# A change to a kernel

A Trainium2 kernel in raw Bass. Each change is traced through the code before it is run; then its result is given, and at the end why.

## The inputs

From the reference program:

~~~python
D_MODEL = 1024
BATCH = 1
SEQ = 512
DEPTH = 1
N_META = 16
M_HEADS = 4
M_HEAD_DIM = D_MODEL // 8
M_WIDTH = M_HEADS * M_HEAD_DIM
M_CHUNK = 64
CONV_WIDTH = 4
A_HEADS = 8
A_HEAD_DIM = D_MODEL // 16
A_WIDTH = A_HEADS * A_HEAD_DIM
KV_RANK = D_MODEL // 8
IDX_HEADS = 4
IDX_DIM = 64
IDX_SCALE = (IDX_HEADS * IDX_DIM) ** -0.5
TOPK_MAX = 256
Q_BLOCK = 128
REL_BUCKETS = 32
REL_MAX_EXACT = 16
REL_MAX_DIST = 128
N_EXPERTS = 16
N_GROUPS = 4
TOPK_EXPERTS = 2
D_EXPERT = D_MODEL // 2
DN_ALPHA = (2 * DEPTH) ** 0.25
DN_BETA = (8 * DEPTH) ** -0.25
IN_SPLITS = (M_WIDTH, M_WIDTH, M_WIDTH, M_WIDTH, M_HEADS, M_HEADS,
             A_WIDTH, KV_RANK, IDX_HEADS * IDX_DIM, IDX_DIM, IDX_HEADS,
             D_MODEL, D_MODEL)
N_IN = sum(IN_SPLITS)
kernel_name = 'hybrid_mlstm_dsa_moe_deepnorm'
_drawn_inputs = setup_inputs
def setup_inputs(seed: int = 0) -> dict:
    key = jax.random.key(seed)
    ks = jax.random.split(key, 26)
    nrm = lambda k, shape, s: jax.random.normal(k, shape, jnp.float32) * s
    gain = lambda k, shape: 1.0 + nrm(k, shape, 0.02)
    L, D, E = DEPTH, D_MODEL, N_EXPERTS
    b_if = jnp.concatenate([nrm(ks[5], (L, M_HEADS), 0.1),
                            jnp.linspace(3.0, 6.0, M_HEADS)[None] + nrm(ks[6], (L, M_HEADS), 0.1)], axis=-1)
    return {
        'x': nrm(ks[0], (BATCH, SEQ, D), 1.0),
        'meta_tokens': nrm(ks[1], (N_META, D), 1.0),
        'ln_in_g': gain(ks[2], (D,)),
        'ln_in_b': nrm(ks[3], (D,), 0.02),
        'w_in': nrm(ks[4], (L, D, N_IN), D ** -0.5),
        'conv_w': nrm(ks[7], (L, CONV_WIDTH, 2 * M_WIDTH), CONV_WIDTH ** -0.5),
        'b_if': b_if,
        'mnorm_g': gain(ks[8], (L, M_WIDTH)),
        'kv_norm_g': gain(ks[9], (L, KV_RANK)),
        'w_uk': nrm(ks[10], (L, A_HEADS, KV_RANK, A_HEAD_DIM), KV_RANK ** -0.5),
        'w_uv': nrm(ks[11], (L, A_HEADS, KV_RANK, A_HEAD_DIM), KV_RANK ** -0.5),
        'w_branch_m': nrm(ks[12], (L, M_WIDTH, D), M_WIDTH ** -0.5),
        'w_branch_a': nrm(ks[13], (L, A_WIDTH, D), A_WIDTH ** -0.5),
        'w_out': nrm(ks[14], (L, D, D), D ** -0.5 * DN_BETA),
        'ln1_g': gain(ks[15], (L, D)),
        'ln1_b': nrm(ks[16], (L, D), 0.02),
        'w_router': nrm(ks[17], (D, E), D ** -0.5),
        'b_router': nrm(ks[18], (E,), 0.01),
        'w_gate': nrm(ks[19], (L, E, D, D_EXPERT), D ** -0.5),
        'w_up': nrm(ks[20], (L, E, D, D_EXPERT), D ** -0.5),
        'w_down': nrm(ks[21], (L, E, D_EXPERT, D), D_EXPERT ** -0.5 * DN_BETA),
        'ln2_g': gain(ks[22], (L, D)),
        'ln2_b': nrm(ks[23], (L, D), 0.02),
        'rel_bias': nrm(ks[24], (REL_BUCKETS, A_HEADS), 0.2),
    }
def setup_inputs(seed=0):
    import zlib
    import numpy as np
    out = dict(_drawn_inputs(seed))
    spreads = {}
    factors = {'mnorm_g': 4.464, 'kv_norm_g': 4.53, 'ln2_g': 2.823, 'ln2_b': 2.909}
    for name, (base, spread) in spreads.items():
        noise = np.random.default_rng([zlib.crc32(name.encode()), seed]).standard_normal(out[name].shape)
        drawn = base * np.exp(spread * noise) if base else spread * noise
        out[name] = jnp.asarray(drawn.astype(out[name].dtype))
    for name, factor in factors.items():
        out[name] = (out[name] * factor).astype(out[name].dtype)
    return out
~~~

## The kernel

This version passes the check below. Parts that the changes do not touch are left out, as marked.

~~~python
import math
from contextlib import ExitStack
import numpy as np
import concourse.bass as bass
from concourse import mybir
F32 = mybir.dt.float32
F32R = mybir.dt.float32r
F16 = mybir.dt.float16
BF16 = mybir.dt.bfloat16
I32 = mybir.dt.int32
U32 = mybir.dt.uint32
ALU = mybir.AluOpType
ACT = mybir.ActivationFunctionType
AX = mybir.AxisListType
P = 128
D = 1024
KC = D // P
S = 512
TT = S // P
META = 16
T = META + S
MH = 4
MW = MH * P
CONV = 4
AH, AD = 8, 64
R = 128
IH, ID = 4, 64
TOPK = min(256, S // 4)
BUCKETS, MAX_EXACT, MAX_DIST = 32, 16, 128
NE, GROUPS, EG = 16, 4, 4
F = 512
ALPHA = 2 ** 0.25
LN_EPS = 1e-5
RMS_EPS = 1e-6
NEG_MASK = -1e30
NOT_CAUSAL = -3.0e38
TAKEN = -3.3e38
C_QM, C_KM, C_VM, C_OM = 0, 512, 1024, 1536
C_I, C_F, C_QA, C_KV, C_QI, C_KI, C_WI, C_GM, C_GA = 2048, 2052, 2056, 2568, 2696, 2952, 3016, 3020, 4044
UNIT = 2048
RAW, SPL = 3, 2
MR, MSPL = 6, 3
TILES_E = S // P
LISTS = TILES_E * NE
NO_TOKEN = 2 * S
STRIP = T
FX = STRIP + P - 1 + 1
def bucket_of(dist):
    n = np.maximum(dist, 0)
    nf = np.maximum(n, MAX_EXACT).astype(np.float32)
    large = MAX_EXACT + (np.log(nf / np.float32(MAX_EXACT)) / np.float32(math.log(MAX_DIST / MAX_EXACT))
                         * np.float32(BUCKETS - MAX_EXACT)).astype(np.int32)
    return np.where(n < MAX_EXACT, n, np.minimum(large, BUCKETS - 1))
class Chain:
    def __init__(self, eng, sem):
        self.eng, self.sem, self.n = eng, sem, 0
    def __call__(self, ins):
        self.n += 1
        ins.then_inc(self.sem, 1)
        self.eng.wait_ge(self.sem, self.n)
def bcast_rows(ap, n, offset=0):
    return bass.AP(tensor=ap.tensor, offset=ap.offset + offset, ap=[[0, P], [1, n]])
def build(nc, a, onehot, router_const, entries, no_token, out, h_dram, table_dram, h1_dram, list_dram, y_dram):
    w_in = a["w_in"][0].rearrange("(c p) n -> p c n", p=P)
    with ExitStack() as ctx:
        base = 16640
        def at(name, shape, dtype, kb):
            return nc.alloc_sbuf_tensor_at(name, shape, dtype, offset=base + int(kb * 1024))
        def sem(name):
            return ctx.enter_context(nc.semaphore(name))
# ... lines 71 to 74 left out
        def little(name, shape, dtype=F32):
            nonlocal small_at
            n = int(np.prod(shape[1:])) * (2 if dtype in (BF16, F16) else 4)
            t = at(name, shape, dtype, small_at)
            small_at += -(-n // 32) * 32 / 1024
            assert small_at <= 62, small_at
            return t
# ... lines 82 to 90 left out
        mhalf = little("mhalf", [P, TT * MH])
# ... lines 92 to 95 left out
        css = little("css", [P, TT + 1])
        crs = little("crs", [P, TT + 1])
# ... lines 98 to 111 left out
        relb = little("relb", [BUCKETS, AH])
# ... lines 113 to 130 left out
        A0 = 62.0
# ... lines 132 to 135 left out
        v_ext = at("v_ext", [P, TT + 1, MH, P + 1], F32, A0 + 51)
# ... lines 137 to 159 left out
        rows = at("rows", [P, 3, T], F32, A0 + 128)
# ... lines 161 to 168 left out
        o_lat = at("o_lat", [P, AH // 2, P], F32, A0 + 102.5)
        wuv = at("wuv", [P, AH, AD], F32, A0 + 104.5)
        h_aT = at("h_aT", [P, AH // 2, S], F32, A0 + 136.5)
        ftab = at("ftab", [P, 2, FX], F32, A0 + 128)
        oneh = at("oneh", [BUCKETS, FX], F32, A0 + 139.5)
        gT = at("gT", [P, 2 * KC, S], F32, A0 + 69.5)
        hm_hi = at("hm_hi", [P, MH, S], F32R, A0 + 34)
# ... lines 176 to 204 left out
        bank = [ctx.enter_context(nc.psum_tensor(f"bank{i}", [P, 512], F32)) for i in range(4)]
        wide = [ctx.enter_context(nc.psum_tensor(f"wide{i}", [P, 1024], F32)) for i in range(2)]
# ... lines 207 to 233 left out
        table_stored = [sem(f"table_stored{i}") for i in range(2)]
# ... lines 235 to 237 left out
        def proj(c0, n, to=0):
            return (w_in[:, :, c0:c0 + n], to, n)
# ... lines 240 to 243 left out
        U_GATE = len(units)
        for g in range(8):
            units.append([proj(C_GM + 256 * g, 256)])
        U_BR = len(units)
# ... lines 248 to 251 left out
        U_OUT = len(units)
# ... lines 253 to 256 left out
        NU = len(units)
        def unit3(t, slot, u):
            return t[:, slot, :].rearrange("p (c n) -> p c n", c=KC if u < U_BR else 4)
        B_SMALL, B_QI, B_QA, B_KM, B_QM, B_V, B_O, B_QLAT = 0, 1, 3, 7, 11, 15, 19, 23
        B_NUM = B_QLAT + AH
        B_PT = B_NUM + 2 * MH
        B_GATE = B_PT + TT * AH
        B_END = B_GATE + 16
        DOFF = [0, 512, 896, 1152, 1280]
        MOFF = [0, P, 3 * P, 6 * P]
        def last_use(u):
            if u == 0:
                return q["ckv_done"], 1
            if u < U_GATE:
                return q["block_done"], B_QI + 2 * u
            if u < U_BR:
                return q["block_done"], B_GATE + 2 * (u - U_GATE) + 2
            if u < U_OUT:
                return q["ba_done" if (u - U_BR) % 2 else "bm_done"], 4 * ((u - U_BR) // 2 + 1)
            return q["z_part"], TT * (u - U_OUT + 1)
        def expert_unit(e, part):
            if part < 4:
                w = a["w_gate" if part < 2 else "w_up"][0]
                half = w[bass.ds(e, 1), (part % 2) * (D // 2):(part % 2 + 1) * (D // 2), :]
                return half.rearrange("o (k p) n -> p (o k) n", p=P)
            half = a["w_down"][0][bass.ds(e, 1), :, (part % 2) * (D // 2):(part % 2 + 1) * (D // 2)]
            return half.rearrange("o (k p) n -> p (o k) n", p=P)
        block = ctx.enter_context(nc.Block())
        @block.sync
        def _(sp):
# ... lines 287 to 293 left out
            def load(u):
                if u >= RAW:
                    sp.wait_ge(q["lo_ready"], u - RAW + 1)
                for src, to, n in units[u]:
                    sp.dma_start(unit3(raw, u % RAW, u)[:, :, to:to + n], src).then_inc(raw_loaded[u % RAW], 16)
# ... lines 299 to 301 left out
            for i in range(CONV):
                sp.dma_start(cw[:, i, :], a["conv_w"][0, i].rearrange("(b p) -> p b", p=P), allow_slow_non_contiguous=True).then_inc(q["load_late"], 16)
            sp.dma_start(bif[64:68, 0:1], a["b_if"][0, 0:MH].rearrange("(p o) -> p o", o=1)).then_inc(q["load_late"], 16)
            sp.dma_start(bif[96:100, 0:1], a["b_if"][0, MH:2 * MH].rearrange("(p o) -> p o", o=1)).then_inc(q["load_late"], 16)
            sp.dma_start(mng[:, :], a["mnorm_g"][0].rearrange("(b p) -> p b", p=P), allow_slow_non_contiguous=True).then_inc(q["load_late"], 16)
            sp.dma_start(gbc[:, :], bcast_rows(a["ln_in_g"], D)).then_inc(q["load_late"], 16)
            sp.dma_start(bbc[:, :], bcast_rows(a["ln_in_b"], D)).then_inc(q["load_late"], 16)
            sp.dma_start(kvg[:, :], bcast_rows(a["kv_norm_g"], R)).then_inc(q["load_late"], 16)
            load(2)
            for h in range(AH):
                sp.wait_ge(q["table_out"], 2 * h + 2)
                sp.dma_start(table_dram[h], ftab[:, h % 2, :]).then_inc(table_stored[h % 2], 16)
            for i in range(TT):
                sp.wait_ge(q["h_ready"], i + 1)
                sp.dma_start(h_dram[i * P:(i + 1) * P, :], xn[:, i, :]).then_inc(q["h_stored"], 16)
            for u in range(RAW, U_GATE):
                load(u)
                if u == 4:
                    sp.wait_ge(q["hi_x"], KC + 1)
# ... lines 321 to 325 left out
            for stored in table_stored:
                sp.wait_ge(stored, 16 * AH // 2)
            for h in range(AH):
                src = bass.AP(tensor=table_dram.tensor, offset=table_dram.offset + h * P * FX + P - 1,
# ... lines 330 to 347 left out
            def m_load(u, e, part, slot):
                sp.dma_start(m_raw[:, slot, :].rearrange("p (c n) -> p c n", c=4), expert_unit(e, part)).then_inc(m_loaded[slot], 16)
# ... lines 350 to 386 left out
        def _(pool):
# ... lines 388 to 400 left out
            nc.gpsimd.tensor_copy(ident_b[:, :], ident[:, :]).then_inc(q["const_done"], 1)
            pool.wait_ge(q["const_done"], 1)
            for h in range(MH):
                step(nc.gpsimd.tensor_copy(sel_row[64:68, h, :], ident[64:68, 64 + h:65 + h].to_broadcast([MH, P])))
# ... lines 405 to 410 left out
            step(nc.gpsimd.memset(mask[:, 0:P], 0.0))
            step(nc.gpsimd.affine_select(out=mask[:, 0:P], in_=mask[:, 0:P], compare_op=ALU.is_ge, fill=NEG_MASK,
                                         base=0, pattern=[[-1, P]], channel_multiplier=1))
            nc.gpsimd.memset(v_ext[:, :, :, P:P + 1], 1.0).then_inc(q["const_done"], 1)
            pool.wait_ge(q["const_done"], 2)
            for i in range(TT + 1):
                n = P if i < TT else META
                pool.wait_ge(q["var_ready"], i + 1)
                nc.gpsimd.tensor_tensor(rstd[0:n, i:i + 1], mv[0:n, i, 1:2], mhalf[0:n, 0:1], ALU.pow).then_inc(q["rstd_ready"], 1)
                pool.wait_ge(q["rstd_ready"], i + 1)
            pool.wait_ge(q["load_late"], 16 * 10)
# ... lines 422 to 424 left out
                step(nc.gpsimd.tensor_tensor(xn[:, i, :], xn[:, i, :], gbc[:, :], ALU.mult))
                nc.gpsimd.tensor_tensor(xn[:, i, :], xn[:, i, :], bbc[:, :], ALU.add).then_inc(q["h_ready"], 1)
                pool.wait_ge(q["h_ready"], i + 1)
            pool.wait_ge(q["h_stored"], 16 * TT)
            step(nc.gpsimd.memset(pre[:, :, 0:CONV - 1], 0.0))
            for stored in table_stored:
                pool.wait_ge(stored, 16 * AH // 2)
            nc.gpsimd.memset(rows[96:100, 2, :], 0.0).then_inc(q["const_done"], 1)
            pool.wait_ge(q["const_done"], 3)
            pool.wait_ge(q["cvar_ready"], 1)
            nc.gpsimd.tensor_tensor(crs[:, :], css[:, :], mhalf[:, 0:TT + 1], ALU.pow).then_inc(q["crs_ready"], 1)
            pool.wait_ge(q["crs_ready"], 1)
            pool.wait_ge(q["hvar_ready"], 1)
            nc.gpsimd.tensor_tensor(hscl[:, :], hvar[:, :], mhalf[:, :], ALU.pow).then_inc(q["hrs_ready"], 1)
            pool.wait_ge(q["hrs_ready"], 1)
            pool.wait_ge(q["late_consts"], 16 * 8)
            for i in range(TT):
                pool.wait_ge(q["var1_ready"], i + 1)
                nc.gpsimd.tensor_tensor(rstd1[:, i:i + 1], mv1[:, i, 1:2], mhalf[:, 0:1], ALU.pow).then_inc(q["rstd1_ready"], 1)
                pool.wait_ge(q["rstd1_ready"], i + 1)
            for i in range(TT):
# ... lines 446 to 456 left out
            def gather(e, done, sem=None):
                nc.gpsimd.tensor_copy(now_source[:, :], source_row[:, bass.ds(e, 1)]).then_inc(q["pool_move"], 1)
                pool.wait_ge(q["pool_move"], done + 1)
                pool.sem_inc(q["pool_go"], 1)
                pool.indirect_dma_start(xg[:, :], None, h1_dram[:, :], bass.IndirectOffsetOnAxis(ap=now_source[:, 0:1].bitcast(U32), axis=0)).then_inc(sem or q["gathered"], 16)
            def scatter(e, done, sem=None):
                nc.gpsimd.tensor_copy(now_result[:, :], result_row[:, bass.ds(e, 1)]).then_inc(q["pool_move"], 1)
                pool.wait_ge(q["pool_move"], done + 1)
                pool.sem_inc(q["pool_go"], 1)
                pool.indirect_dma_start(y_dram[:, :], bass.IndirectOffsetOnAxis(ap=now_result[:, 0:1].bitcast(U32), axis=0),
                                        ye[:, :], None, bounds_check=2 * S - 1, oob_is_err=False).then_inc(sem or q["scattered"], 16)
            pool.wait_ge(q["z_part"], 4 * TT)
            pool.sem_inc(q["ye_free"], 1)
            gather(0, 0)
            pool.wait_ge(q["xe_done"], 1)
            gather(1, 1)
            for i in range(TT):
                nc.gpsimd.tensor_tensor(h1[:, i, :], h1[:, i, :], alpha[:, 0:1].to_broadcast([P, D]), ALU.mult).then_inc(q["alpha_ready"], 1)
                pool.wait_ge(q["alpha_ready"], i + 1)
            with pool.Fori(1, NE) as e:
                pool.wait_ge(q["xe_done"], e + 1)
                pool.sem_inc(q["pool_go"], 1)
                gather(e + 1, e * 2)
                pool.wait_ge(q["y_out"], e + 1)
                pool.sem_inc(q["pool_go"], 1)
                scatter(e - 1, e * 2 + 1)
                pool.wait_ge(q["scattered"], e * 16)
                pool.sem_inc(q["ye_free"], 1)
            pool.wait_ge(q["y_out"], NE + 1)
            scatter(NE - 1, 2 * NE)
            pool.wait_ge(q["scattered"], 16 * NE)
            over = pool.value_load(most[0:1, 0:1], min_val=0, max_val=S)
            with pool.If(over > P):
# ... lines 490 to 498 left out
            for i in range(TT):
                pool.wait_ge(q["var2_ready"], i + 1)
                nc.gpsimd.tensor_tensor(rstd1[:, i:i + 1], mv1[:, i, 1:2], mhalf[:, 0:1], ALU.pow).then_inc(q["rstd2_ready"], 1)
                pool.wait_ge(q["rstd2_ready"], i + 1)
        def load_total(u):
            return 16 * sum(len(units[j]) for j in range(u % RAW, u + 1, RAW))
        @block.scalar
        def _(act):
            step = Chain(act, q["act_step"])
            def split_hi(u):
                act.wait_ge(raw_loaded[u % RAW], load_total(u))
                if u >= SPL:
                    act.wait_ge(*last_use(u - SPL))
                nc.scalar.activation(w_hi[:, u % SPL, :], raw[:, u % RAW, :], ACT.Copy).then_inc(q["hi_ready"], 1)
            for h in range(AH):
                act.wait_ge(q["table_done"], h + 1)
                if h >= 2:
                    act.wait_ge(table_stored[h % 2], 16 * (h // 2))
                two = (h % 2) * 2
                nc.scalar.activation(ftab[:, h % 2, 0:512], bank[two][:, :], ACT.Copy).then_inc(q["table_out"], 1)
                nc.scalar.activation(ftab[:, h % 2, 512:FX], bank[two + 1][:, 0:FX - 512], ACT.Copy).then_inc(q["table_out"], 1)
            split_hi(0)
            split_hi(1)
            act.wait_ge(q["load_consts"], 16 * 2)
            for c in range(KC):
# ... lines 524 to 528 left out
                act.wait_ge(q["affine_x"], c + 1)
                nc.scalar.activation(hT_hi[:, c, META:T], tmpT[:, c % 2, :], ACT.Copy).then_inc(q["hi_x"], 1)
            act.wait_ge(q["xt_done"], KC + 1)
            for c in range(KC):
                step(nc.scalar.activation(tmpM[:, c, :], bank[2][:, c * META:(c + 1) * META], ACT.Identity,
                                          bias=lnb[:, c:c + 1], scale=lng[:, c:c + 1]))
            nc.scalar.activation(hT_hi[:, :, 0:META], tmpM[:, :, :], ACT.Copy).then_inc(q["hi_x"], 1)
            act.wait_ge(q["block_done"], B_SMALL + 1)
            for stored in table_stored:
                act.wait_ge(stored, 16 * AH // 2)
            step(nc.scalar.activation(kidx2[0:64, :], bank[0][0:64, :], ACT.Copy))
            step(nc.scalar.activation(kidx2[64:128, :], bank[0][0:64, :], ACT.Copy))
            step(nc.scalar.activation(smallT[64:128, 0:META], bank[2][64:128, 0:META], ACT.Copy))
            nc.scalar.activation(smallT[64:128, META:T], bank[0][64:128, :], ACT.Copy).then_inc(q["block_out"], 1)
            act.wait_ge(q["block_out"], 1)
            act.wait_ge(q["load_late"], 16 * 10)
            step(nc.scalar.activation(rows[96:100, 0, :], smallT[96:100, :], ACT.Abs, bias=bif[96:100, 0:1]))
            step(nc.scalar.activation(rows[96:100, 0, :], rows[96:100, 0, :], ACT.Exp, scale=-1.0))
            nc.scalar.activation(rows[96:100, 0, :], rows[96:100, 0, :], ACT.Ln, bias=1.0).then_inc(q["fabs_ready"], 1)
            act.wait_ge(q["ckv_done"], 1)
            act.wait_ge(q["const_done"], 1)
            act.wait_ge(q["h_stored"], 16 * TT)
            for i in range(TT + 1):
# ... lines 552 to 557 left out
            split_hi(2)
            def evac(b, dst, func=ACT.Copy):
                act.wait_ge(q["block_done"], b + 1)
                src = bank[b % 2][:, :]
                if len(dst.shape) == 3:
                    src = bank[b % 2][:, 0:dst.shape[1] * dst.shape[2]].rearrange("p (x y) -> p x y", x=dst.shape[1])
                elif len(dst.shape) == 4:
                    src = src.rearrange("p (x y z) -> p x y z", x=dst.shape[1], y=dst.shape[2])
                nc.scalar.activation(dst, src, func).then_inc(q["block_out"], 1)
            act.wait_ge(q["h_stored"], 16 * TT)
            evac(B_QI, qidxT[:, 0, :])
            evac(B_QI + 1, qidxT[:, 1, :])
            split_hi(3)
            def index_relu(n):
                act.wait_ge(q["idx_done"], n + 1)
                if n:
                    act.wait_ge(q["relu_used"], n)
                for i in range(IH):
                    w = P * (n + 2)
                    nc.scalar.activation(relu[:, i, 0:w], bank[4 + i][:, 0:w], ACT.Relu).then_inc(q["relu_ready"], 1)
            def conv_in(i):
                b = B_KM + i
                if i >= 2:
                    act.wait_ge(q["conv_done"], i - 1)
                else:
                    act.wait_ge(q["const_done"], 3)
                evac(b, pre[:, i % 2, CONV - 1 + META:])
                act.wait_ge(q["meta_done"], i // 2 + 1)
                nc.scalar.activation(pre[:, i % 2, CONV - 1:CONV - 1 + META], bank[2][:, 32 + META * i:32 + META * (i + 1)],
                                     ACT.Copy).then_inc(q["meta_out"], 1)
            def silu(i):
                act.wait_ge(q["conv_done"], i + 1)
                dst = (kT if i < MH else qT)[:, i % MH, :]
                nc.scalar.activation(dst, cacc[:, i % 2, :], ACT.Silu).then_inc(q["silu_done"], 1)
            index_relu(0)
            evac(B_QA, qaT[:, 0, :])
            evac(B_QA + 1, qaT[:, 1, :])
            split_hi(4)
            evac(B_QA + 2, qaT[:, 2, :])
            evac(B_QA + 3, qaT[:, 3, :])
            index_relu(1)
            split_hi(5)
            act.wait_ge(q["ct_done"], 1)
            step(nc.scalar.activation(cT[:, META:T], bank[3][:, :], ACT.Copy))
            nc.scalar.activation(cT[:, 0:META], bank[2][:, 288:288 + META], ACT.Copy).then_inc(q["ct_ready"], 1)
            act.wait_ge(q["wukt_done"], 1)
            nc.scalar.activation(wukT[:, :, :], bank[3][:, :].rearrange("p (x y) -> p x y", x=AH // 2), ACT.Copy).then_inc(q["wukt_ready"], 1)
            conv_in(0)
            conv_in(1)
# ... lines 607 to 620 left out
            split_hi(9)
            silu(4)
            silu(5)
            act.wait_ge(q["const_done"], 2)
            for n in range(2):
                for t2 in range(2):
                    evac(B_V + 2 * n + t2, v_ext[:, 2 * t2:2 * t2 + 2, 2 * n:2 * n + 2, 0:P])
                split_hi(10 + n)
                silu(6 + n)
            nc.scalar.activation(v_ext[0:META, TT, :, 0:P], bank[3][0:META, :].rearrange("p (x y) -> p x y", x=MH), ACT.Copy).then_inc(q["vm_ready"], 1)
            for i in range(MH):
                evac(B_O + i, oT[:, i, :], ACT.Sigmoid)
                if i % 2:
                    split_hi(U_GATE + i // 2)
            act.wait_ge(q["m_ready"], 1)
            nc.scalar.activation(rows[64:68, 0, :], rows[64:68, 0, :], ACT.Exp, scale=-1.0).then_inc(q["em_ready"], 1)
            for h in range(AH):
                act.wait_ge(q["block_done"], B_QLAT + h + 1)
# ... lines 639 to 657 left out
            def exps(n):
                w = META + P * (n // 2 + 1)
                for i in range(4):
                    h = 4 * (n % 2) + i
                    act.wait_ge(q["l_ready"], 4 * n + i + 1)
                    nc.scalar.activation(prob[:, h, 0:w], prob[:, h, 0:w], ACT.Exp, scale=-1.0, bias=nmax[:, h:h + 1],
                                         accum_out=psums[:, h:h + 1]).then_inc(q["e_ready"], 1)
# ... lines 665 to 694 left out
            def m_split_hi(u, slot, times, m_slot):
                act.wait_ge(m_loaded[slot], times)
                act.wait_ge(q["m_used"], u)
                nc.scalar.activation(m_hi[:, m_slot, :], m_raw[:, slot, :], ACT.Copy).then_inc(q["m_hi_ready"], 1)
# ... lines 699 to 709 left out
            def xe_hi_out(e):
                act.wait_ge(q["xe_done"], e + 1)
                nc.scalar.activation(xe_hi[:, :, :], wide[1][:, :].rearrange("p (c x) -> p c x", c=KC), ACT.Copy).then_inc(q["xe_hi_ready"], 1)
            def silu_gate(e, used):
                act.wait_ge(q["m_used"], used)
                nc.scalar.activation(gate[:, :], bank[0][:, :], ACT.Silu).then_inc(q["gate_ready"], 1)
            def hd_hi_out(e):
                act.wait_ge(q["hd_done"], e + 1)
                nc.scalar.activation(hd_hi[:, :, :], bank[3][:, :].rearrange("p (c x) -> p c x", c=F // P), ACT.Copy).then_inc(q["hd_hi_ready"], 1)
            def result_out(e, used, stored):
                act.wait_ge(q["m_used"], used)
                if stored is not None:
                    act.wait_ge(q["ye_free"], stored)
                nc.scalar.activation(ye[:, :], wide[0][:, :], ACT.Copy).then_inc(q["y_out"], 1)
            act.sem_inc(q["y_out"], 1)
# ... lines 725 to 761 left out
        def _(pe):
            def take(b):
                if b >= 2:
                    pe.wait_ge(q["block_out"], b - 1)
                return bank[b % 2]
            def has(u):
                pe.wait_ge(q["hi_ready"], u + 1)
                pe.wait_ge(q["lo_ready"], u + 1)
                return unit3(w_hi, u % SPL, u), unit3(w_lo, u % SPL, u)
            def product(outp, lhs, rhs, first=True, last=True):
                (lh, ll), (rh, rl) = lhs, rhs
                nc.tensor.matmul(outp, lh, rh, start=first, stop=False)
                nc.tensor.matmul(outp, lh, rl, start=False, stop=False)
                return nc.tensor.matmul(outp, ll, rh, start=False, stop=last)
            def by_channel(outp, u, m, lo, hi):
                wh, wl = has(u)
                for k in range(KC):
                    mm = product(outp, (wh[:, k, m:m + P], wl[:, k, m:m + P]),
                                 (hT_hi[:, k, lo:hi], hT_lo[:, k, lo:hi]), k == 0, k == KC - 1)
                return mm
            def by_token(outp, u, m, n, lo, hi):
                wh, wl = has(u)
                for k in range(KC):
                    mm = product(outp, (hT_hi[:, k, lo:hi], hT_lo[:, k, lo:hi]),
                                 (wh[:, k, m:m + n], wl[:, k, m:m + n]), k == 0, k == KC - 1)
                return mm
            pe.wait_ge(q["table_in"], 32)
            for h in range(AH):
                if h >= 2:
                    pe.wait_ge(q["table_out"], 2 * (h - 1))
                two = (h % 2) * 2
                rb = relb[:, h:h + 1].to_broadcast([BUCKETS, P])
                nc.tensor.matmul(bank[two][:, :], rb, oneh[:, 0:512], start=True, stop=True)
                nc.tensor.matmul(bank[two + 1][:, 0:FX - 512], rb, oneh[:, 512:FX], start=True, stop=True).then_inc(q["table_done"], 1)
            pe.wait_ge(q["const_done"], 1)
            pe.wait_ge(q["xn_ready"], TT)
            for c in range(KC):
# ... lines 799 to 801 left out
                    mm = nc.tensor.transpose(bank[4 + c % 4][:, i * P:(i + 1) * P], xn[:, i, c * P:(c + 1) * P], ident[:, :])
                mm.then_inc(q["xt_done"], 1)
            pe.wait_ge(q["xn_ready"], TT + 1)
            pe.wait_ge(q["table_out"], 2 * AH)
            for c in range(KC):
                mm = nc.tensor.transpose(bank[2][:, c * META:(c + 1) * META], xm[0:META, c * P:(c + 1) * P], ident[0:META, 0:META])
            mm.then_inc(q["xt_done"], 1)
            pe.wait_ge(q["hi_x"], KC + 1)
            pe.wait_ge(q["lo_x"], KC + 1)
            by_channel(bank[2][:, 0:META], 0, 0, 0, META)
            by_token(bank[2][:, 160:160 + R], 0, R, R, 0, P)
            by_channel(take(B_SMALL)[:, :], 0, 0, META, T).then_inc(q["block_done"], 1)
            for i in range(TT):
                mm = by_token(bank[3][:, i * R:(i + 1) * R], 0, R, R, META + i * P, META + (i + 1) * P)
            mm.then_inc(q["ckv_done"], 1)
            def channel_unit(u, b, meta=None):
                for m in range(2):
                    by_channel(take(b + m)[:, :], u, m * P, META, T).then_inc(q["block_done"], 1)
                    if meta is not None and m == 0:
                        if meta:
                            pe.wait_ge(q["meta_out"], meta)
                        for mm in range(2):
                            at_ = 32 + META * (meta + mm)
                            done = by_channel(bank[2][:, at_:at_ + META], u, mm * P, 0, META)
                        done.then_inc(q["meta_done"], 1)
            def index_scores(n):
                if n:
                    pe.wait_ge(q["relu_ready"], 4 * n)
                for i in range(IH):
                    lo = (i % 2) * 64
                    mm = nc.tensor.matmul(bank[4 + i][:, 0:P * (n + 2)], qidxT[lo:lo + 64, i // 2, P * (n + 1):P * (n + 2)],
                                          kidx2[lo:lo + 64, 0:P * (n + 2)], start=True, stop=True)
                mm.then_inc(q["idx_done"], 1)
            channel_unit(1, B_QI)
            pe.wait_ge(q["c_ready"], TT + 1)
            for i in range(TT):
                mm = nc.tensor.transpose(bank[2][:, 448 + 8 * i:456 + 8 * i], smallT[64:72, META + i * P:META + (i + 1) * P], ident[64:72, 64:72])
            mm.then_inc(q["wt_done"], 1)
            pe.wait_ge(q["block_out"], B_QI + 2)
            index_scores(0)
            channel_unit(2, B_QA)
            channel_unit(3, B_QA + 2)
            index_scores(1)
            pe.wait_ge(q["widx_ready"], 1)
# ... lines 846 to 997 left out
            def router(i):
                pe.wait_ge(q["h1t_out"], KC * (i + 1))
                for c in range(KC):
                    mm = nc.tensor.matmul(bank[0][:, i * NE:(i + 1) * NE], h1T[:, c, i * P:(i + 1) * P], wr[:, c, :], start=(c == 0), stop=(c == KC - 1))
                return mm
# ... lines 1003 to 1022 left out
            def m_unit(u, m_slot, outp, part, x_hi, x_lo):
                pe.wait_ge(q["m_lo_ready"], u)
                wh = m_hi[:, m_slot, :].rearrange("p (c n) -> p c n", c=4)
                wl = m_lo[:, m_slot, :].rearrange("p (c n) -> p c n", c=4)
                for k in range(4):
                    kk = k + 4 * (part or 0)
                    mm = product(outp, (x_hi[:, kk, :], x_lo[:, kk, :]), (wh[:, k, :], wl[:, k, :]),
                                 k == 0 and part != 1, k == 3 and part != 0)
                mm.then_inc(q["m_used"], 1)
            def tokens(e, gathered):
                pe.wait_ge(q["gathered"], gathered)
                for c in range(KC):
                    mm = nc.tensor.transpose(wide[1][:, c * P:(c + 1) * P], xg[:, c * P:(c + 1) * P], ident[:, :])
                mm.then_inc(q["xe_done"], 1)
            def hidden(e):
                pe.wait_ge(q["hid_ready"], e + 1)
                for c in range(F // P):
                    mm = nc.tensor.transpose(bank[3][:, c * P:(c + 1) * P], hid[:, c * P:(c + 1) * P], ident[:, :])
                mm.then_inc(q["hd_done"], 1)
# ... lines 1042 to 1091 left out
        def _(dve):
            step = Chain(dve, q["vec_step"])
            v = nc.vector
            def split_lo(u):
                dve.wait_ge(q["hi_ready"], u + 1)
                if u >= SPL:
                    dve.wait_ge(*last_use(u - SPL))
                v.tensor_tensor(w_lo[:, u % SPL, :], raw[:, u % RAW, :], w_hi[:, u % SPL, :].bitcast(F32), ALU.subtract).then_inc(q["lo_ready"], 1)
            tiles = [(xn[:, i, :], P) for i in range(TT)] + [(xm[:, :], META)]
            for i, (x, n) in enumerate(tiles):
# ... lines 1102 to 1106 left out
            for i, (x, n) in enumerate(tiles):
                dve.wait_ge(q["rstd_ready"], i + 1)
                v.tensor_scalar(x[0:n, :], x[0:n, :], mv[0:n, i, 0:1], rstd[0:n, i:i + 1], ALU.subtract, ALU.mult).then_inc(q["xn_ready"], 1)
            split_lo(0)
            split_lo(1)
            for c in range(KC):
                dve.wait_ge(q["hi_x"], c + 1)
                v.tensor_tensor(hT_lo[:, c, META:T], tmpT[:, c % 2, :], hT_hi[:, c, META:T].bitcast(F32), ALU.subtract).then_inc(q["lo_x"], 1)
            dve.wait_ge(q["hi_x"], KC + 1)
            v.tensor_tensor(hT_lo[:, :, 0:META], tmpM[:, :, :], hT_hi[:, :, 0:META].bitcast(F32), ALU.subtract).then_inc(q["lo_x"], 1)
            dve.wait_ge(q["css_ready"], 1)
            step(v.tensor_scalar(css[:, 0:TT], css[:, 0:TT], 1.0 / R, RMS_EPS, ALU.mult, ALU.add))
            v.tensor_scalar(css[0:META, TT:TT + 1], css[0:META, TT:TT + 1], 1.0 / R, RMS_EPS, ALU.mult, ALU.add).then_inc(q["cvar_ready"], 1)
            split_lo(2)
            dve.wait_ge(q["crs_ready"], 1)
            for i in range(TT + 1):
                n = P if i < TT else META
                src = bank[3][:, i * R:(i + 1) * R] if i < TT else bank[2][0:META, 160:160 + R]
                v.scalar_tensor_tensor(out=c_tok[0:n, i, :], in0=src, scalar=crs[0:n, i:i + 1], in1=kvg[0:n, :],
                                       op0=ALU.mult, op1=ALU.mult).then_inc(q["c_ready"], 1)
            dve.wait_ge(q["fabs_ready"], 1)
            dve.wait_ge(q["const_done"], 3)
            step(v.tensor_scalar(rows[96:100, 1, :], smallT[96:100, :], bif[96:100, 0:1], 0.0, ALU.add, ALU.min))
            step(v.tensor_tensor(rows[96:100, 1, :], rows[96:100, 1, :], rows[96:100, 0, :], ALU.subtract))
            step(v.tensor_tensor_scan(rows[64:68, 0, :], rows[96:100, 1, :], rows[96:100, 2, :], 0.0, ALU.add, ALU.add))
# ... lines 1132 to 1134 left out
            step(v.tensor_tensor(rows[64:68, 0, :], rows[64:68, 0, :], rows[64:68, 2, :], ALU.add))
            v.tensor_scalar(rows[64:68, 2, :], rows[64:68, 2, :], -1.0, None, ALU.mult).then_inc(q["m_ready"], 1)
            dve.wait_ge(q["wt_done"], 1)
            v.tensor_scalar(widx[:, :, :], bank[2][:, 448:480].rearrange("p (i x) -> p i x", i=TT)[:, :, 4:8],
# ... lines 1139 to 1156 left out
            def topk(n, r0, r1):
                w = P * (n + 2)
                for _ in range(r0, r1):
                    step(v.max(top8[:, :], score[:, 0:w]))
                    step(v.match_replace(score[:, 0:w], top8[:, :], score[:, 0:w], TAKEN))
            def mask_out(n):
                w = P * (n + 2)
                v.tensor_scalar(mask[:, MOFF[n + 1]:MOFF[n + 1] + w], score[:, 0:w], TAKEN, NEG_MASK, ALU.not_equal, ALU.mult).then_inc(q["mask_ready"], 1)
                dve.wait_ge(q["mask_ready"], n + 1)
# ... lines 1166 to 1253 left out
            def biased(n):
                qb = n // 2
                w = META + P * (qb + 1)
                for i in range(4):
                    h = 4 * (n % 2) + i
                    dve.wait_ge(q["logits_done"], 4 * n + i + 1)
                    if n >= 2 and i == 0:
                        dve.wait_ge(q["block_done"], B_PT + 4 * (n - 1))
                    v.tensor_tensor_reduce(out=prob[:, h, 0:w], in0=wide[(4 * n + i) % 2][:, 512 - META:512 - META + w],
                                           in1=strips[:, h, STRIP - w:STRIP], scale=-1.0, scalar=3.0e38, op0=ALU.add, op1=ALU.min,
                                           accum_out=nmax[:, h:h + 1]).then_inc(q["l_ready"], 1)
# ... lines 1265 to 1313 left out
            def m_split_lo(u, slot, m_slot):
                dve.wait_ge(q["m_hi_ready"], u)
                v.tensor_tensor(m_lo[:, m_slot, :], m_raw[:, slot, :], m_hi[:, m_slot, :].bitcast(F32), ALU.subtract).then_inc(q["m_lo_ready"], 1)
            def h1n(i):
                dve.wait_ge(q["rstd1_ready"], i + 1)
                v.tensor_scalar(h1[:, i, :], h1[:, i, :], mv1[:, i, 0:1], rstd1[:, i:i + 1], ALU.subtract, ALU.mult).then_inc(q["h1n_ready"], 1)
            def shift(i):
                dve.wait_ge(q["rstd2_ready"], i + 1)
                v.tensor_scalar(shift2[:, i:i + 1], mv1[:, i, 0:1], rstd1[:, i:i + 1], -1.0, ALU.mult, ALU.mult).then_inc(q["norm2_ready"], 1)
            def affine2(i):
                dve.wait_ge(q["gain_ready"], i + 1)
                if i == 0:
                    dve.wait_ge(q["late_consts2"], 32)
                step(v.tensor_tensor(h1[:, i, :], h1[:, i, :], g2[:, :], ALU.mult))
                v.tensor_tensor(h1[:, i, :], h1[:, i, :], b2[:, :], ALU.add).then_inc(q["out_ready"], 1)
# ... lines 1329 to 1362 left out
            def first_max(dst, src, order, tmp, n):
                step(v.tensor_reduce(gm, src, AX.X, ALU.max))
                step(v.tensor_tensor(tmp, src, gm.to_broadcast([P, TT, n]), ALU.is_equal))
                step(v.tensor_tensor(tmp, tmp, order, ALU.mult))
                step(v.tensor_reduce(gm, tmp, AX.X, ALU.max))
                step(v.tensor_tensor(dst, tmp, gm.to_broadcast([P, TT, n]), ALU.is_equal))
# ... lines 1369 to 1403 left out
            def xe_lo_out(e):
                dve.wait_ge(q["xe_hi_ready"], e + 1)
                v.tensor_tensor(xe_lo[:, :, :], wide[1][:, :].rearrange("p (c x) -> p c x", c=KC), xe_hi[:, :, :].bitcast(F32), ALU.subtract).then_inc(q["xe_lo_ready"], 1)
            def hidden_out(e, used):
                dve.wait_ge(q["m_used"], used)
                dve.wait_ge(q["gate_ready"], e + 1)
                v.tensor_tensor(hid[:, :], bank[1][:, :], gate[:, :], ALU.mult).then_inc(q["hid_ready"], 1)
            def hd_lo_out(e):
                dve.wait_ge(q["hd_hi_ready"], e + 1)
                v.tensor_tensor(hd_lo[:, :, :], bank[3][:, :].rearrange("p (c x) -> p c x", c=F // P), hd_hi[:, :, :].bitcast(F32), ALU.subtract).then_inc(q["hd_lo_ready"], 1)
# ... lines 1414 to 1452 left out
def kernel(**inputs):
# ... lines 1454 to 1457 left out
    for name, value in inputs.items():
        value = np.ascontiguousarray(value)
        arrays["in_" + name] = value
        a[name] = nc.dram_tensor("in_" + name, value.shape, mybir.dt.from_np(value.dtype), kind="ExternalInput").ap()
    def const(name, value):
        arrays[name] = value
        return nc.dram_tensor(name, value.shape, mybir.dt.from_np(value.dtype), kind="ExternalInput").ap()
# ... lines 1465 to 1467 left out
    out = nc.dram_tensor("out", (1, S, D), F32, kind="ExternalOutput").ap()
    h_dram = nc.dram_tensor("h_dram", (S, D), F32, kind="Internal").ap()
    table_dram = nc.dram_tensor("table_dram", (AH, P, FX), F32, kind="Internal").ap()
# ... lines 1471 to 1475 left out
    h1_dram = nc.dram_tensor("h1_dram", (S, D), F32, kind="Internal").ap()
    list_dram = nc.dram_tensor("list_dram", (P * LISTS, 1), I32, kind="Internal").ap()
    y_dram = nc.dram_tensor("y_dram", (2 * S, D), F32, kind="Internal").ap()
# ... lines 1479 to 1481 left out
~~~

## The check

Each version is built for the chip and then run in the instruction-level simulator with its race detector on. The run must end, and the outputs must be finite and agree with the reference within bounds. A version can fail by a data race, a semaphore race, a deadlock, NaN or inf, wrong values, a read of memory that it has not written, or a refusal by the build. The simulator fills memory that was never written with NaN and refuses most reads of bytes that still belong to an earlier tile. The race detector takes semaphore waits and drains, with what follows from them, as order. Queue order serves between TensorE's matmuls and transposes, except in the row-tile case below; on another engine it does not order a compute instruction's write after an earlier compute instruction's read, whatever the distance. It also counts as data races, when nothing orders them, two engines on one PSUM bank and 32-partition quadrant, reads included; two matmuls from different row tiles of one tiling mode into one bank and quadrant; and two Pool instructions in which different Q7 cores both read or both write the same 16 partitions, the cores being counted from each operand's start partition. A wait on an engine's compute instruction covers its earlier compute instructions. Most reads of SBUF or PSUM bytes last written under another tensor's name are refused, padding included.

## Change 1, to the kernel above

~~~diff
--- before.py
+++ after.py
@@ -169,7 +169,7 @@
         o_lat = at("o_lat", [P, AH // 2, P], F32, A0 + 102.5)
         wuv = at("wuv", [P, AH, AD], F32, A0 + 104.5)
         h_aT = at("h_aT", [P, AH // 2, S], F32, A0 + 136.5)
-        ftab = at("ftab", [P, 2, FX], F32, A0 + 128)
+        ftab = at("ftab", [P, 2, FX], F32, A0 + 51)
         oneh = at("oneh", [BUCKETS, FX], F32, A0 + 139.5)
         gT = at("gT", [P, 2 * KC, S], F32, A0 + 69.5)
         hm_hi = at("hm_hi", [P, MH, S], F32R, A0 + 34)
@@ -308,13 +308,11 @@
             sp.dma_start(bbc[:, :], bcast_rows(a["ln_in_b"], D)).then_inc(q["load_late"], 16)
             sp.dma_start(kvg[:, :], bcast_rows(a["kv_norm_g"], R)).then_inc(q["load_late"], 16)
             load(2)
-            for h in range(AH):
-                sp.wait_ge(q["table_out"], 2 * h + 2)
-                sp.dma_start(table_dram[h], ftab[:, h % 2, :]).then_inc(table_stored[h % 2], 16)
+            load(3)
             for i in range(TT):
                 sp.wait_ge(q["h_ready"], i + 1)
                 sp.dma_start(h_dram[i * P:(i + 1) * P, :], xn[:, i, :]).then_inc(q["h_stored"], 16)
-            for u in range(RAW, U_GATE):
+            for u in range(RAW + 1, U_GATE):
                 load(u)
                 if u == 4:
                     sp.wait_ge(q["hi_x"], KC + 1)
@@ -411,7 +409,7 @@
             step(nc.gpsimd.memset(mask[:, 0:P], 0.0))
             step(nc.gpsimd.affine_select(out=mask[:, 0:P], in_=mask[:, 0:P], compare_op=ALU.is_ge, fill=NEG_MASK,
                                          base=0, pattern=[[-1, P]], channel_multiplier=1))
-            nc.gpsimd.memset(v_ext[:, :, :, P:P + 1], 1.0).then_inc(q["const_done"], 1)
+            nc.gpsimd.memset(rows[96:100, 2, :], 0.0).then_inc(q["const_done"], 1)
             pool.wait_ge(q["const_done"], 2)
             for i in range(TT + 1):
                 n = P if i < TT else META
@@ -425,15 +423,15 @@
                 step(nc.gpsimd.tensor_tensor(xn[:, i, :], xn[:, i, :], gbc[:, :], ALU.mult))
                 nc.gpsimd.tensor_tensor(xn[:, i, :], xn[:, i, :], bbc[:, :], ALU.add).then_inc(q["h_ready"], 1)
                 pool.wait_ge(q["h_ready"], i + 1)
+            pool.wait_ge(q["cvar_ready"], 1)
+            nc.gpsimd.tensor_tensor(crs[:, :], css[:, :], mhalf[:, 0:TT + 1], ALU.pow).then_inc(q["crs_ready"], 1)
+            pool.wait_ge(q["crs_ready"], 1)
             pool.wait_ge(q["h_stored"], 16 * TT)
             step(nc.gpsimd.memset(pre[:, :, 0:CONV - 1], 0.0))
             for stored in table_stored:
                 pool.wait_ge(stored, 16 * AH // 2)
-            nc.gpsimd.memset(rows[96:100, 2, :], 0.0).then_inc(q["const_done"], 1)
+            nc.gpsimd.memset(v_ext[:, :, :, P:P + 1], 1.0).then_inc(q["const_done"], 1)
             pool.wait_ge(q["const_done"], 3)
-            pool.wait_ge(q["cvar_ready"], 1)
-            nc.gpsimd.tensor_tensor(crs[:, :], css[:, :], mhalf[:, 0:TT + 1], ALU.pow).then_inc(q["crs_ready"], 1)
-            pool.wait_ge(q["crs_ready"], 1)
             pool.wait_ge(q["hvar_ready"], 1)
             nc.gpsimd.tensor_tensor(hscl[:, :], hvar[:, :], mhalf[:, :], ALU.pow).then_inc(q["hrs_ready"], 1)
             pool.wait_ge(q["hrs_ready"], 1)
@@ -470,18 +468,24 @@
             gather(0, 0)
             pool.wait_ge(q["xe_done"], 1)
             gather(1, 1)
+            pool.wait_ge(q["xe_done"], 2)
+            gather(2, 2)
             for i in range(TT):
                 nc.gpsimd.tensor_tensor(h1[:, i, :], h1[:, i, :], alpha[:, 0:1].to_broadcast([P, D]), ALU.mult).then_inc(q["alpha_ready"], 1)
                 pool.wait_ge(q["alpha_ready"], i + 1)
-            with pool.Fori(1, NE) as e:
-                pool.wait_ge(q["xe_done"], e + 1)
+            with pool.Fori(1, NE - 1) as e:
+                pool.wait_ge(q["xe_done"], e + 2)
                 pool.sem_inc(q["pool_go"], 1)
-                gather(e + 1, e * 2)
+                gather(e + 2, e * 2 + 1)
                 pool.wait_ge(q["y_out"], e + 1)
                 pool.sem_inc(q["pool_go"], 1)
-                scatter(e - 1, e * 2 + 1)
+                scatter(e - 1, e * 2 + 2)
                 pool.wait_ge(q["scattered"], e * 16)
                 pool.sem_inc(q["ye_free"], 1)
+            pool.wait_ge(q["y_out"], NE)
+            scatter(NE - 2, 2 * NE - 1)
+            pool.wait_ge(q["scattered"], 16 * (NE - 1))
+            pool.sem_inc(q["ye_free"], 1)
             pool.wait_ge(q["y_out"], NE + 1)
             scatter(NE - 1, 2 * NE)
             pool.wait_ge(q["scattered"], 16 * NE)
@@ -510,13 +514,15 @@
                 if u >= SPL:
                     act.wait_ge(*last_use(u - SPL))
                 nc.scalar.activation(w_hi[:, u % SPL, :], raw[:, u % RAW, :], ACT.Copy).then_inc(q["hi_ready"], 1)
-            for h in range(AH):
-                act.wait_ge(q["table_done"], h + 1)
-                if h >= 2:
-                    act.wait_ge(table_stored[h % 2], 16 * (h // 2))
-                two = (h % 2) * 2
-                nc.scalar.activation(ftab[:, h % 2, 0:512], bank[two][:, :], ACT.Copy).then_inc(q["table_out"], 1)
-                nc.scalar.activation(ftab[:, h % 2, 512:FX], bank[two + 1][:, 0:FX - 512], ACT.Copy).then_inc(q["table_out"], 1)
+            def tables_out(h0):
+                for h in (h0, h0 + 1):
+                    act.wait_ge(q["table_done"], h + 1)
+                    if h >= 2:
+                        act.wait_ge(table_stored[h % 2], 16 * (h // 2))
+                    nc.scalar.activation(ftab[:, h % 2, :], wide[h % 2][:, 0:FX], ACT.Copy).then_inc(q["table_out"], 1)
+                for h in (h0, h0 + 1):
+                    act.wait_ge(q["table_out"], h + 1)
+                    act.dma_start(table_dram[h], ftab[:, h % 2, :]).then_inc(table_stored[h % 2], 16)
             split_hi(0)
             split_hi(1)
             act.wait_ge(q["load_consts"], 16 * 2)
@@ -533,15 +539,15 @@
                 step(nc.scalar.activation(tmpM[:, c, :], bank[2][:, c * META:(c + 1) * META], ACT.Identity,
                                           bias=lnb[:, c:c + 1], scale=lng[:, c:c + 1]))
             nc.scalar.activation(hT_hi[:, :, 0:META], tmpM[:, :, :], ACT.Copy).then_inc(q["hi_x"], 1)
+            tables_out(0)
             act.wait_ge(q["block_done"], B_SMALL + 1)
-            for stored in table_stored:
-                act.wait_ge(stored, 16 * AH // 2)
             step(nc.scalar.activation(kidx2[0:64, :], bank[0][0:64, :], ACT.Copy))
             step(nc.scalar.activation(kidx2[64:128, :], bank[0][0:64, :], ACT.Copy))
             step(nc.scalar.activation(smallT[64:128, 0:META], bank[2][64:128, 0:META], ACT.Copy))
             nc.scalar.activation(smallT[64:128, META:T], bank[0][64:128, :], ACT.Copy).then_inc(q["block_out"], 1)
             act.wait_ge(q["block_out"], 1)
             act.wait_ge(q["load_late"], 16 * 10)
+            tables_out(2)
             step(nc.scalar.activation(rows[96:100, 0, :], smallT[96:100, :], ACT.Abs, bias=bif[96:100, 0:1]))
             step(nc.scalar.activation(rows[96:100, 0, :], rows[96:100, 0, :], ACT.Exp, scale=-1.0))
             nc.scalar.activation(rows[96:100, 0, :], rows[96:100, 0, :], ACT.Ln, bias=1.0).then_inc(q["fabs_ready"], 1)
@@ -566,8 +572,10 @@
                 nc.scalar.activation(dst, src, func).then_inc(q["block_out"], 1)
             act.wait_ge(q["h_stored"], 16 * TT)
             evac(B_QI, qidxT[:, 0, :])
+            tables_out(4)
             evac(B_QI + 1, qidxT[:, 1, :])
             split_hi(3)
+            tables_out(6)
             def index_relu(n):
                 act.wait_ge(q["idx_done"], n + 1)
                 if n:
@@ -589,9 +597,9 @@
                 act.wait_ge(q["conv_done"], i + 1)
                 dst = (kT if i < MH else qT)[:, i % MH, :]
                 nc.scalar.activation(dst, cacc[:, i % 2, :], ACT.Silu).then_inc(q["silu_done"], 1)
-            index_relu(0)
             evac(B_QA, qaT[:, 0, :])
             evac(B_QA + 1, qaT[:, 1, :])
+            index_relu(0)
             split_hi(4)
             evac(B_QA + 2, qaT[:, 2, :])
             evac(B_QA + 3, qaT[:, 3, :])
@@ -621,7 +629,7 @@
             split_hi(9)
             silu(4)
             silu(5)
-            act.wait_ge(q["const_done"], 2)
+            act.wait_ge(q["const_done"], 3)
             for n in range(2):
                 for t2 in range(2):
                     evac(B_V + 2 * n + t2, v_ext[:, 2 * t2:2 * t2 + 2, 2 * n:2 * n + 2, 0:P])
@@ -785,14 +793,13 @@
                     mm = product(outp, (hT_hi[:, k, lo:hi], hT_lo[:, k, lo:hi]),
                                  (wh[:, k, m:m + n], wl[:, k, m:m + n]), k == 0, k == KC - 1)
                 return mm
-            pe.wait_ge(q["table_in"], 32)
-            for h in range(AH):
-                if h >= 2:
-                    pe.wait_ge(q["table_out"], 2 * (h - 1))
-                two = (h % 2) * 2
-                rb = relb[:, h:h + 1].to_broadcast([BUCKETS, P])
-                nc.tensor.matmul(bank[two][:, :], rb, oneh[:, 0:512], start=True, stop=True)
-                nc.tensor.matmul(bank[two + 1][:, 0:FX - 512], rb, oneh[:, 512:FX], start=True, stop=True).then_inc(q["table_done"], 1)
+            def tables(h0):
+                for h in (h0, h0 + 1):
+                    if h >= 2:
+                        pe.wait_ge(q["table_out"], h - 1)
+                    rb = relb[:, h:h + 1].to_broadcast([BUCKETS, P])
+                    nc.tensor.matmul(wide[h % 2][:, 0:512], rb, oneh[:, 0:512], start=True, stop=True)
+                    nc.tensor.matmul(wide[h % 2][:, 512:FX], rb, oneh[:, 512:FX], start=True, stop=True).then_inc(q["table_done"], 1)
             pe.wait_ge(q["const_done"], 1)
             pe.wait_ge(q["xn_ready"], TT)
             for c in range(KC):
@@ -802,12 +809,13 @@
                     mm = nc.tensor.transpose(bank[4 + c % 4][:, i * P:(i + 1) * P], xn[:, i, c * P:(c + 1) * P], ident[:, :])
                 mm.then_inc(q["xt_done"], 1)
             pe.wait_ge(q["xn_ready"], TT + 1)
-            pe.wait_ge(q["table_out"], 2 * AH)
             for c in range(KC):
                 mm = nc.tensor.transpose(bank[2][:, c * META:(c + 1) * META], xm[0:META, c * P:(c + 1) * P], ident[0:META, 0:META])
             mm.then_inc(q["xt_done"], 1)
             pe.wait_ge(q["hi_x"], KC + 1)
             pe.wait_ge(q["lo_x"], KC + 1)
+            pe.wait_ge(q["table_in"], 32)
+            tables(0)
             by_channel(bank[2][:, 0:META], 0, 0, 0, META)
             by_token(bank[2][:, 160:160 + R], 0, R, R, 0, P)
             by_channel(take(B_SMALL)[:, :], 0, 0, META, T).then_inc(q["block_done"], 1)
@@ -832,14 +840,18 @@
                     mm = nc.tensor.matmul(bank[4 + i][:, 0:P * (n + 2)], qidxT[lo:lo + 64, i // 2, P * (n + 1):P * (n + 2)],
                                           kidx2[lo:lo + 64, 0:P * (n + 2)], start=True, stop=True)
                 mm.then_inc(q["idx_done"], 1)
+            tables(2)
             channel_unit(1, B_QI)
+            tables(4)
             pe.wait_ge(q["c_ready"], TT + 1)
             for i in range(TT):
                 mm = nc.tensor.transpose(bank[2][:, 448 + 8 * i:456 + 8 * i], smallT[64:72, META + i * P:META + (i + 1) * P], ident[64:72, 64:72])
             mm.then_inc(q["wt_done"], 1)
+            tables(6)
+            channel_unit(2, B_QA)
+            pe.wait_ge(q["table_out"], AH)
             pe.wait_ge(q["block_out"], B_QI + 2)
             index_scores(0)
-            channel_unit(2, B_QA)
             channel_unit(3, B_QA + 2)
             index_scores(1)
             pe.wait_ge(q["widx_ready"], 1)
@@ -1107,13 +1119,14 @@
             for i, (x, n) in enumerate(tiles):
                 dve.wait_ge(q["rstd_ready"], i + 1)
                 v.tensor_scalar(x[0:n, :], x[0:n, :], mv[0:n, i, 0:1], rstd[0:n, i:i + 1], ALU.subtract, ALU.mult).then_inc(q["xn_ready"], 1)
-            split_lo(0)
-            split_lo(1)
             for c in range(KC):
+                if c == 2:
+                    split_lo(0)
                 dve.wait_ge(q["hi_x"], c + 1)
                 v.tensor_tensor(hT_lo[:, c, META:T], tmpT[:, c % 2, :], hT_hi[:, c, META:T].bitcast(F32), ALU.subtract).then_inc(q["lo_x"], 1)
             dve.wait_ge(q["hi_x"], KC + 1)
             v.tensor_tensor(hT_lo[:, :, 0:META], tmpM[:, :, :], hT_hi[:, :, 0:META].bitcast(F32), ALU.subtract).then_inc(q["lo_x"], 1)
+            split_lo(1)
             dve.wait_ge(q["css_ready"], 1)
             step(v.tensor_scalar(css[:, 0:TT], css[:, 0:TT], 1.0 / R, RMS_EPS, ALU.mult, ALU.add))
             v.tensor_scalar(css[0:META, TT:TT + 1], css[0:META, TT:TT + 1], 1.0 / R, RMS_EPS, ALU.mult, ALU.add).then_inc(q["cvar_ready"], 1)
@@ -1125,7 +1138,7 @@
                 v.scalar_tensor_tensor(out=c_tok[0:n, i, :], in0=src, scalar=crs[0:n, i:i + 1], in1=kvg[0:n, :],
                                        op0=ALU.mult, op1=ALU.mult).then_inc(q["c_ready"], 1)
             dve.wait_ge(q["fabs_ready"], 1)
-            dve.wait_ge(q["const_done"], 3)
+            dve.wait_ge(q["const_done"], 2)
             step(v.tensor_scalar(rows[96:100, 1, :], smallT[96:100, :], bif[96:100, 0:1], 0.0, ALU.add, ALU.min))
             step(v.tensor_tensor(rows[96:100, 1, :], rows[96:100, 1, :], rows[96:100, 0, :], ALU.subtract))
             step(v.tensor_tensor_scan(rows[64:68, 0, :], rows[96:100, 1, :], rows[96:100, 2, :], 0.0, ALU.add, ALU.add))
~~~

### Trace

1. Hunks in order.
- `ftab` moves from A0+128 (over `rows`) to A0+51 (over `v_ext`).
- SP drops the table stores and their `table_out` waits, issues `load(3)` before the `h_dram` stores, and starts its loop at u=4.
- Pool swaps the memsets (`rows` gives `const_done` 2, `v_ext` gives 3) and moves the `crs` pow ahead of the `h_stored` wait.
- Pool gathers two experts ahead, runs `Fori(1, NE - 1)` and peels one scatter: `xe_done`, `pool_move`, `y_out`, `scattered`, `xg`, `source_row`.
- ACT gains `tables_out`: one copy per head out of `wide`, then the store from ACT; four calls; its `table_stored` wait goes; `index_relu(0)` moves; the wait before `v_ext` becomes 3.
- PE gains `tables` into `wide[h % 2]`, four calls, and a wait `table_out >= 8` before `index_scores(0)`.
- DVE moves `split_lo(0)` and `split_lo(1)` later and waits `const_done` 2.

2. Shapes and bytes. FX = 528+127+1 = 656. `ftab` is 2×656×4 = 5248 bytes; `v_ext` is 5×4×129×4 = 10320 bytes from the same start, so `ftab` lies inside it. The matmuls write 512 and 144 columns, one bank each. The Trainium skill (Advanced Engine Details and Errata) states that trn2 reads several PSUM banks in one instruction, which covers the 656-column copy. ACT is a legal issuer of a plain DMA.

3. Does `tables(0)` overwrite `wide` while the transposes are being read? `bank` is built with 4 entries yet indexed `bank[4 + c % 4]`; the definition of entries 4 to 7 is left out. PSUM has 8 banks and 4+2×2 are allocated, so they must be halves of `wide`. `tables(0)` follows `hi_x >= 9` and `lo_x >= 9`. The ninth `hi_x` is ACT's last instruction of that phase and covers its earlier reads; `lo_x` 9 does the same for DVE. Closed.

4. Table counters, one increment per head now. h=0,1: PE free, ACT waits `table_done` 1, 2. h=2: PE waits `table_out >= 1`, the copy of h=0 from `wide[0]`. h=3 waits 2, h=7 waits 6 (h=5, `wide[1]`). ACT overwrites `ftab` slot 0 at h=2 after `table_stored[0] >= 16`, at h=6 after 48; slot 1 at h=7 after 48. Each store waits `table_out >= h + 1`. Each semaphore has one DMA in flight and ends at 64 = `16 * AH // 2`, the value SP and Pool expect. `index_scores(0)` reuses `wide` after `table_out >= 8`. All consistent.

5. Cycle test, PE against ACT. `tables(2)` needs `tables_out(0)`, which needs only `tables(0)`. `channel_unit(1)` block 2 needs `block_out >= 1` from the `smallT` copy. `tables(4)` needs `tables_out(2)`, placed after `block_done` 1 and `load_late`. `c_ready` needs `crs_ready`, from Pool, now before any `table_stored` wait; in the old place it would have waited on `tables(6)`, which follows `c_ready`. DVE's `split_lo(2)` needs `split_hi(2)`, which needs `ckv_done`. `tables(6)` needs `tables_out(4)`, after `evac(B_QI)`. `channel_unit(2)` needs `block_out` 2 and 3, both before `tables_out(6)`. `block_done` 4 and 5 arrive before PE's `table_out >= 8` wait, so `evac(B_QA)` and `evac(B_QA + 1)` run, then `index_relu(0)` meets `idx_done` 1. `split_hi(3)` needs `block_done >= 3` and `load(3)`. No cycle.

6. `load(3)` waits `lo_ready >= 1`, now raised at c=2 on DVE. That needs `hi_x` 1 and 2, which come from `xt_done` and lines partly left out; nothing printed there depends on SP work after `load(2)`. The `h_dram` stores are only delayed. `has(0)` follows `lo_x` 9 and `has(1)` follows `split_lo(1)`, which needs only `hi_ready` 2. This closes.

7. Is `v_ext` written while `ftab` is live? The Pool memset follows both `table_stored >= 64`. ACT's `v_ext` evacuations and the `vm_ready` copy follow `const_done >= 3`, which carries those waits. `conv_in` still waits 3, and the `pre` memset still precedes it. The ones column is therefore written under `v_ext` before ACT's first `v_ext` write. PE's readers of `v_ext` are left out, as is any earlier tenant of A0+51; `tables_out(0)` starts after `lo_x` 9 and `xn_ready` 5.

8. `rows` spans A0+128 for 3×528×4 = 6336 bytes, no longer shared with `ftab`, and ends before `oneh` at A0+139.5. DVE's scan reads `rows[96:100, 2, :]` after `const_done >= 2`, the new memset. ACT writes row 0, other bytes. The removed `table_stored` wait guarded this alias. Does a late `oneh` read collide? `h_aT` (136.5 to 144.5) is written in the attention phase, far after `table_done` 8. Nothing open.

9. Pool neighbours. The moved pow follows `h_ready` 4 and is followed by its own `crs_ready` wait; the `rows` memset sits between a stepped instruction and `const_done >= 2`. Ordered.

10. Expert counters. `pool_move`: gathers 0, 1, 2 wait 1, 2, 3. e=1: gather(3) waits 4, scatter(0) waits 5. e=7: 16, 17. e=14: gather(16) waits 30, scatter(13) waits 31. Peeled scatter(14) waits 32, scatter(15) waits 33. The old total was 2+30+1 = 33 and the highest gather index was also 16. `gathered` totals 17×16 as before; `ye_free` totals 1+14+1 = 16, as 1+15 before. Counts match.

11. Is `xg` overwritten early, and can waits mix increments? gather(j) now uniformly follows `xe_done >= j`, meaning `tokens(j-1)` finished reading `xg`, which also implies gather(j-1) landed and released `now_source`. One gather is in flight at a time. In the old loop e=1 waited `xe_done >= 2` for gather(2): the same rule. Scatter(k) still waits `y_out >= k + 2`.

12. Does the new Pool order deadlock? Scatter(e-1) now also sits behind `xe_done >= e + 2`, that is `tokens(e+1)`. `result_out(e)` needs `ye_free` from scatter(e-1). A cycle requires `tokens(e+1)` to depend on `result_out(e)`. The PE, ACT and DVE expert loops are left out. On the printed lines `tokens` waits only on `gathered`, and `result_out(e)` needs the down matmuls of expert e. Likewise `alpha_ready` now follows `xe_done >= 2`; its consumers are left out. No printed line forms the cycle.

13. Weighing. No printed access is left unordered and every counter meets its producer. The unprinted expert loops leave a deadlock as the main residual possibility, an unseen tenant of A0+51 the next. The riskiest new access is the `v_ext` memset over `ftab`, closed by `pool.wait_ge(stored, 16 * AH // 2)`, with the `wide` reuse closed by `pe.wait_ge(q["table_out"], AH)`. The forecast is a pass.

Verdict before the run: it passes the check (chance of passing: 62 in 100).

### Result

The version passed the check.

## Why change 1 passed

A near version deadlocked:

~~~text
DeadlockException: Deadlock detected!
simulate(): machine quiescent with 34 timeline(s) still parked — deadlock:
  core 0 I-1895: parked on SemWait { wait: SyncWait { sync_type: semaphore, id: 132, ant_name: Some("c_ready"), wait_mode: sem_ge_imm, wait_value: Some(5), wait_reg: None }, receive_overhead_ns: 29 }
  core 0 I-233: parked on SemWait { wait: SyncWait { sync_type: semaphore, id: 122, ant_name: Some("lo_ready"), wait_mode: sem_ge_imm, wait_value: Some(4), wait_reg: None }, receive_overhead_ns: 0 }
[cut]
~~~

From that version to this one:

~~~diff
--- before.py
+++ after.py
@@ -424,4 +424,7 @@
                 nc.gpsimd.tensor_tensor(xn[:, i, :], xn[:, i, :], bbc[:, :], ALU.add).then_inc(q["h_ready"], 1)
                 pool.wait_ge(q["h_ready"], i + 1)
+            pool.wait_ge(q["cvar_ready"], 1)
+            nc.gpsimd.tensor_tensor(crs[:, :], css[:, :], mhalf[:, 0:TT + 1], ALU.pow).then_inc(q["crs_ready"], 1)
+            pool.wait_ge(q["crs_ready"], 1)
             pool.wait_ge(q["h_stored"], 16 * TT)
             step(nc.gpsimd.memset(pre[:, :, 0:CONV - 1], 0.0))
@@ -430,7 +433,4 @@
             nc.gpsimd.memset(v_ext[:, :, :, P:P + 1], 1.0).then_inc(q["const_done"], 1)
             pool.wait_ge(q["const_done"], 3)
-            pool.wait_ge(q["cvar_ready"], 1)
-            nc.gpsimd.tensor_tensor(crs[:, :], css[:, :], mhalf[:, 0:TT + 1], ALU.pow).then_inc(q["crs_ready"], 1)
-            pool.wait_ge(q["crs_ready"], 1)
             pool.wait_ge(q["hvar_ready"], 1)
             nc.gpsimd.tensor_tensor(hscl[:, :], hvar[:, :], mhalf[:, :], ALU.pow).then_inc(q["hrs_ready"], 1)
~~~

The most fragile place is the wait order among PE, ACT, Pool and DVE. The rule comes from the code: no wait may depend on an increment queued behind that wait.

PE now issues `tables(6)` after `pe.wait_ge(q["c_ready"], TT + 1)`, value 5. Pool's `pool.wait_ge(stored, 16 * AH // 2)`, value 64, needs the stores of heads 6 and 7 from `tables_out(6)`, and these need `tables(6)`. DVE raises `c_ready` only after `dve.wait_ge(q["crs_ready"], 1)`.

In the near version the `crs` pow stood behind those `table_stored` waits. The cycle ran: `c_ready` needs `crs_ready`, which needs `table_stored` 64, which needs `tables(6)`, which needs `c_ready`. The message parks I-1895 on `c_ready` 5, the value of PE's wait. I-233 on `lo_ready` 4 is likely SP's `load(6)`, which waits 6 − 3 + 1 = 4, a bystander behind the stalled DVE.

This version keeps it right by placing `nc.gpsimd.tensor_tensor(crs[:, :], css[:, :], mhalf[:, 0:TT + 1], ALU.pow)` before the `table_stored` waits. It then needs `cvar_ready`, which DVE raises after `css_ready`. The producer of `css_ready` is left out; if it is ACT's loop after the `ckv_done` wait, the only tables ahead of it are `tables(0)` and `tables(2)`, both issued before PE's wait. The original kernel had the near version's Pool order, protected because PE built all eight tables first, before any `c_ready` wait. Behaviour on the chip: not run.

The trace in hindsight. Step 5 decided it: it named the exact cycle through `crs_ready`, `table_stored`, `tables(6)` and `c_ready` that the old place of the pow would close. Step 13 ranked the `v_ext` memset as the riskiest access, while the near run points to the Pool order of step 5. Step 3 rested on an inference about `bank[4 + c % 4]`, and steps 6, 7 and 12 rested on left-out lines. For the simulator, the pass settles the doubts about a deadlock in the expert loops, the later `alpha_ready`, and an earlier tenant of A0+51.

To carry over. When a producer is moved later on its engine's queue, list the waits that now precede it, and follow every consumer of its semaphore on other engines to see whether an increment for one of those waits is queued behind that consumer.
